# Reordering of the index-query projection tiles and their PSUM banks ahead of the indexer's score loop

A Trainium2 kernel in raw Bass, reviewed for correctness before it was run.

## The reference

~~~python
import math
import jax, jax.numpy as jnp
from jax import lax
import numpy as np
D_MODEL = 1024
BATCH = 1
SEQ = 512
DEPTH = 2
N_MIXERS = 2
N_HEADS = 16
A_LATENT = 128
A_VHEAD = 64
IDX_HEADS = 8
IDX_DIM = 64
TOPK_MAX = 256
Q_BLOCK = 128
B_KV_HEADS = 2
B_HEAD_DIM = 64
WINDOW = 128
D_FF = ((8 * D_MODEL + 3 * 256 - 1) // (3 * 256)) * 256
REL_BUCKETS = 32
REL_MAX_DIST = 128
EPS = 1e-6
A_SIZES = [N_HEADS * A_LATENT, A_LATENT, IDX_HEADS * IDX_DIM, IDX_DIM, IDX_HEADS]
A_IN = sum(A_SIZES)
B_SIZES = [N_HEADS * B_HEAD_DIM, B_KV_HEADS * B_HEAD_DIM, B_KV_HEADS * B_HEAD_DIM]
B_IN = sum(B_SIZES)
N_A_LAYERS = (DEPTH + 1) // 2
N_B_LAYERS = DEPTH // 2
kernel_name = "hybrid_dsa_swa_sink_t5bias_swiglu"
def _split(proj, sizes):
    offs, o = [], 0
    for s in sizes[:-1]:
        o += s
        offs.append(o)
    return jnp.split(proj, offs, axis=-1)
def rms_norm(x, g):
    xf = x.astype(jnp.float32)
    y = xf * lax.rsqrt(jnp.mean(xf * xf, axis=-1, keepdims=True) + EPS)
    return (y * g.astype(jnp.float32)).astype(x.dtype)
def rel_bucket(rel):
    n = jnp.maximum(rel, 0)
    max_exact = REL_BUCKETS // 2
    nf = jnp.maximum(n, max_exact).astype(jnp.float32)
    large = max_exact + (jnp.log(nf / max_exact) / math.log(REL_MAX_DIST / max_exact)
                         * (REL_BUCKETS - max_exact)).astype(jnp.int32)
    large = jnp.minimum(large, REL_BUCKETS - 1)
    return jnp.where(n < max_exact, n, large)
def dsa_mixer(h, w_in, latent_g, w_uv, w_out, rel_bias):
    B, T, _ = h.shape
    H, R = N_HEADS, A_LATENT
    k_sel = min(TOPK_MAX, T // 4)
    nblk = T // Q_BLOCK
    q_lat, c_kv, q_idx, k_idx, w_idx = _split(h @ w_in, A_SIZES)
    q_lat = q_lat.reshape(B, T, H, R)
    q_idx = q_idx.reshape(B, T, IDX_HEADS, IDX_DIM)
    c_kv = rms_norm(c_kv, latent_g)
    w_idx = w_idx * (IDX_HEADS ** -0.5)
    def to_blocks(a):
        return jnp.moveaxis(a.reshape((B, nblk, Q_BLOCK) + a.shape[2:]), 1, 0)
    s_pos = jnp.arange(T)
    def block(args):
        i, qlb, qib, wib = args
        t_pos = i * Q_BLOCK + jnp.arange(Q_BLOCK)
        dots = jnp.einsum('bqjd,bsd->bqjs', qib, k_idx) * (IDX_DIM ** -0.5)
        score = jnp.einsum('bqj,bqjs->bqs', wib, jax.nn.relu(dots)).astype(jnp.float32)
        causal = s_pos[None, :] <= t_pos[:, None]
        score = jnp.where(causal[None], score, -jnp.inf)
        _, idx = lax.top_k(score, k_sel)
        valid = idx <= t_pos[None, :, None]
        kv = jax.vmap(lambda c, ix: c[ix])(c_kv, idx)
        logits = jnp.einsum('bqhr,bqkr->bhqk', qlb, kv).astype(jnp.float32) * (R ** -0.5)
        bias = rel_bias[rel_bucket(t_pos[None, :, None] - idx)]
        logits = logits + jnp.transpose(bias, (0, 3, 1, 2)).astype(jnp.float32)
        logits = jnp.where(valid[:, None], logits, -jnp.inf)
        p = jax.nn.softmax(logits, axis=-1).astype(kv.dtype)
        return jnp.einsum('bhqk,bqkr->bqhr', p, kv)
    o = lax.map(block, (jnp.arange(nblk), to_blocks(q_lat), to_blocks(q_idx), to_blocks(w_idx)))
    o = jnp.moveaxis(o, 0, 1).reshape(B, T, H, R)
    o = jnp.einsum('bthr,hrd->bthd', o, w_uv).reshape(B, T, H * A_VHEAD)
    return o @ w_out
def swa_mixer(h, w_in, b_in, sinks, w_out, b_out, rel_bias):
    B, T, _ = h.shape
    W, G, KV, Dh = WINDOW, N_HEADS // B_KV_HEADS, B_KV_HEADS, B_HEAD_DIM
    nb = T // W
    q, k, v = _split(h @ w_in + b_in, B_SIZES)
    q = q.reshape(B, nb, W, KV, G, Dh)
    k = k.reshape(B, nb, W, KV, Dh)
    v = v.reshape(B, nb, W, KV, Dh)
    def with_prev(a):
        prev = jnp.pad(a, ((0, 0), (1, 0), (0, 0), (0, 0), (0, 0)))[:, :-1]
        return jnp.concatenate([prev, a], axis=2)
    kk, vv = with_prev(k), with_prev(v)
    logits = jnp.einsum('bnqkgd,bnskd->bnkgqs', q, kk).astype(jnp.float32) * (Dh ** -0.5)
    rel = (W + jnp.arange(W))[:, None] - jnp.arange(2 * W)[None, :]
    in_win = (rel >= 0) & (rel < W)
    key_exists = (jnp.arange(nb)[:, None] * W + jnp.arange(2 * W)[None, :] - W) >= 0
    mask = in_win[None] & key_exists[:, None, :]
    bias = rel_bias[rel_bucket(rel)].reshape(W, 2 * W, KV, G)
    logits = logits + jnp.transpose(bias, (2, 3, 0, 1)).astype(jnp.float32)
    logits = jnp.where(mask[None, :, None, None], logits, -jnp.inf)
    sink = jnp.broadcast_to(sinks.reshape(KV, G)[None, None, :, :, None, None].astype(jnp.float32),
                            logits.shape[:-1] + (1,))
    p = jax.nn.softmax(jnp.concatenate([logits, sink], axis=-1), axis=-1)[..., :-1]
    o = jnp.einsum('bnkgqs,bnskd->bnqkgd', p.astype(vv.dtype), vv)
    return o.reshape(B, T, N_HEADS * Dh) @ w_out + b_out
def swiglu(h, w_gate_up, w_down):
    g, u = jnp.split(h @ w_gate_up, 2, axis=-1)
    return (jax.nn.silu(g) * u) @ w_down
def setup_inputs(seed: int = 0) -> dict:
    key = jax.random.key(seed)
    ks = jax.random.split(key, 20)
    f = jnp.float32
    def w(k, shape, fan_in):
        return jax.random.normal(k, shape, f) * (fan_in ** -0.5)
    def gain(k, shape):
        return 1.0 + 0.02 * jax.random.normal(k, shape, f)
    return {
        "x": jax.random.normal(ks[0], (BATCH, SEQ, D_MODEL), f),
        "rel_bias": 0.5 * jax.random.normal(ks[1], (REL_BUCKETS, N_HEADS), f),
        "attn_norm": gain(ks[2], (DEPTH, D_MODEL)),
        "ffn_norm": gain(ks[3], (DEPTH, D_MODEL)),
        "final_norm": gain(ks[4], (D_MODEL,)),
        "a_w_in": w(ks[5], (N_A_LAYERS, D_MODEL, A_IN), D_MODEL),
        "a_latent_norm": gain(ks[6], (N_A_LAYERS, A_LATENT)),
        "a_w_uv": w(ks[7], (N_A_LAYERS, N_HEADS, A_LATENT, A_VHEAD), A_LATENT),
        "a_w_out": w(ks[8], (N_A_LAYERS, N_HEADS * A_VHEAD, D_MODEL), N_HEADS * A_VHEAD),
        "b_w_in": w(ks[9], (N_B_LAYERS, D_MODEL, B_IN), D_MODEL),
        "b_b_in": 0.02 * jax.random.normal(ks[10], (N_B_LAYERS, B_IN), f),
        "b_sinks": 0.5 * jax.random.normal(ks[11], (N_B_LAYERS, N_HEADS), f),
        "b_w_out": w(ks[12], (N_B_LAYERS, N_HEADS * B_HEAD_DIM, D_MODEL), N_HEADS * B_HEAD_DIM),
        "b_b_out": 0.02 * jax.random.normal(ks[13], (N_B_LAYERS, D_MODEL), f),
        "ffn_w_gate_up": w(ks[14], (DEPTH, D_MODEL, 2 * D_FF), D_MODEL),
        "ffn_w_down": w(ks[15], (DEPTH, D_FF, D_MODEL), D_FF),
    }
def reference(x, rel_bias, attn_norm, ffn_norm, final_norm,
              a_w_in, a_latent_norm, a_w_uv, a_w_out,
              b_w_in, b_b_in, b_sinks, b_w_out, b_b_out,
              ffn_w_gate_up, ffn_w_down):
    for layer in range(DEPTH):
        j = layer // N_MIXERS
        h = rms_norm(x, attn_norm[layer])
        if layer % N_MIXERS == 0:
            x = x + dsa_mixer(h, a_w_in[j], a_latent_norm[j], a_w_uv[j], a_w_out[j], rel_bias)
        else:
            x = x + swa_mixer(h, b_w_in[j], b_b_in[j], b_sinks[j], b_w_out[j], b_b_out[j], rel_bias)
        h = rms_norm(x, ffn_norm[layer])
        x = x + swiglu(h, ffn_w_gate_up[layer], ffn_w_down[layer])
    return rms_norm(x, final_norm)
_drawn_inputs = setup_inputs
def setup_inputs(seed=0):
    import zlib
    import numpy as np
    out = dict(_drawn_inputs(seed))
    spreads = {}
    factors = {'ffn_norm': 2.842,
     'final_norm': 8.289,
     'a_latent_norm': 6.796,
     'b_b_in': 21.914,
     'b_sinks': 31.51,
     'b_b_out': 18.451}
    for name, (base, spread) in spreads.items():
        noise = np.random.default_rng([zlib.crc32(name.encode()), seed]).standard_normal(out[name].shape)
        drawn = base * np.exp(spread * noise) if base else spread * noise
        out[name] = __import__('jax').numpy.asarray(drawn.astype(out[name].dtype))
    for name, factor in factors.items():
        out[name] = (out[name] * factor).astype(out[name].dtype)
    return out
~~~

## The kernel before

This version passed the check below.

Parts that the change does not touch are left out, as marked.

~~~python
from contextlib import ExitStack
import numpy as np
import concourse.bass as bass
from concourse import mybir
F32 = mybir.dt.float32
F32R = mybir.dt.float32r
ALU = mybir.AluOpType
ACT = mybir.ActivationFunctionType
P = 128
D = 1024
T = 512
DM = D // P
NB = T // P
FF = 2816
FT = FF // P
H = 16
R = 128
DH = 64
JI = 8
TOPK = 128
BUCKETS, MAX_DIST = 32, 128
EPS = 1e-6
BIG = 1e30
TAKEN = -3e38
A_CKV, A_QI, A_KI = H * R, H * R + R, H * R + R + JI * DH
OFF = [0, P, 3 * P, 6 * P]
CAUSAL = 10 * P
OFFB = [0, P, 3 * P, 5 * P]
WIN = 7 * P
C_ID, C_DUP, C_CAUSAL, C_HOT = 0, P, 2 * P, 3 * P
ROW_A, ROW_B = 640, 384
GLEN = ROW_A + ROW_B
C_END = C_HOT + GLEN
# ... lines 34 to 37 left out
SLOT = 2048
KD = FT // 2
CUT_WIDE, CUT_DOWN = (1024, 2048), (768, KD * P)
# ... lines 41 to 51 left out
SQ_BANK = (4, 5, 7)
B_OUT_BANK = (4, 1, 2, 3, 0, 1, 2, 3)
# ... lines 54 to 70 left out
def trunk(nc, x_in, rel_bias, par_in, a_w_in, a_w_uv, a_w_out, b_w_in, b_sinks, b_w_out,
          w_gate_up, w_down, consts, bias_row, bias_toep, out):
    ctx = ExitStack()
    with ctx:
        def sb(name, shape, dt=F32, where=ctx):
            return where.enter_context(nc.sbuf_tensor(name, shape, dt))
        def sem(name):
            return ctx.enter_context(nc.semaphore(name))
# ... lines 79 to 132 left out
        am.close()
        qi_hi, qi_lo = q_hi[:, 8:12, :], q_lo[:, 8:12, :]
        ki_hi, ki_lo = q_hi[:, 12, :], q_lo[:, 12, :]
        kw = prob0[:, 0:T]
# ... lines 137 to 182 left out
        ps = ctx.enter_context(nc.psum_tensor("ps", [P, 8, T], F32))
# ... lines 184 to 186 left out
        G_ATTN, G_FFN, G_FINAL, B_IN, B_OUT, G_LAT = (0, 8), (16, 24), 32, 40, 50, 58
        GAIN = [G_ATTN[0], G_FFN[0], G_ATTN[1], G_FFN[1]]
# ... lines 189 to 205 left out
        g_mm, g_done, row_out, toep_out = sem("g_mm"), sem("g_done"), sem("row_out"), sem("toep_out")
        kw_done, ki_dup, ki_h, ki_l, w_tr, w_done = (sem(n) for n in
                                                     ("kw_done", "ki_dup", "ki_h", "ki_l", "w_tr", "w_done"))
        qi_h, qi_l = sem("qi_h"), sem("qi_l")
        dots, relu_done, acc_done, acc_zero = sem("dots"), sem("relu_done"), sem("acc_done"), sem("acc_zero")
        craw_done, csq_done, css_sum, cstd_done, crstd_done, cn_done = (
# ... lines 212 to 242 left out
        TAB = 16
# ... lines 244 to 460 left out
            for n in range(S_BO + 2, S_F1 + 2):
                split_lo(n)
            feed_forward(S_F1, S_D1)
        @block.tensor
        def _(pe):
            def mm3(dst, wh, wl, xh, xl, start, stop, **kw):
                nc.tensor.matmul(dst, wh, xh, start=start, stop=False, **kw)
                nc.tensor.matmul(dst, wh, xl, start=False, stop=False, **kw)
                return nc.tensor.matmul(dst, wl, xh, start=False, stop=stop, **kw)
            def mm3_two(dst, wh, wl, xh, xl):
                for w, x, first, end in ((wh, xh, True, False), (wh, xl, False, False), (wl, xh, False, True)):
                    for u in range(2):
                        last = nc.tensor.matmul(dst[u], w[u], x[u], start=first, stop=end)
                return last
            def tile(dst, n, it, col, ncol, rhs_hi, rhs_lo, k0=0, nk=DM, start=True, stop=True):
                second = 0 if S_BQ <= n < S_BO else (CUT_DOWN if nk == KD else CUT_WIDE)[0] // ncol
                for k in range(nk):
                    if col == 0 and k in (0, second):
                        pe.wait_ge(lo_done, 2 * n + 1 + (k >= second) + 4 * it)
                    c = k * ncol + col
                    last = mm3(dst, w_hi[:, n % 2, c:c + P], w_lo[:, n % 2, c:c + P],
                               rhs_hi(k0 + k), rhs_lo(k0 + k), start and k == 0, stop and k == nk - 1)
                last.then_inc(unit_done, 1)
            def first_tiles(dst, n, e, ks=range(DM)):
                for k in ks:
                    if k in (0, CUT_WIDE[0] // 256):
                        pe.wait_ge(lo_done, 2 * n + 1 + (k > 0))
                    pe.wait_ge(xlo_done, DM * e + k + 1)
                    for u in range(2):
                        c = k * 256 + u * P
                        last = mm3(dst[u], w_hi[:, n % 2, c:c + P], w_lo[:, n % 2, c:c + P],
                                   xh(k), xl(k), k == 0, k == DM - 1)
                        if k == DM - 1:
                            last.then_inc(unit_done, 1)
            def xh(k):
                return xs_hi[:, k * T:(k + 1) * T]
            def xl(k):
                return xs_lo[:, k * T:(k + 1) * T]
            def norm_sum(e):
                pe.wait_ge(ss_done, DM * (e + 1))
                nc.tensor.matmul(ps[:, 6, :], ones[:, :], ss[:, :], start=True, stop=True).then_inc(ss_sum, 1)
            def x_turn(half):
                pe.wait_ge(x_in_s[half], 16 * NB)
                for m in range(half * DM // 2, (half + 1) * DM // 2):
                    if m == 6:
                        pe.wait_ge(g_done, 2)
                    for t in range(NB):
                        last = nc.tensor.transpose(ps[:, m, t * P:(t + 1) * P],
                                                   x_tok[:, t, m * P:(m + 1) * P], ident)
                    last.then_inc(x_tr, 1)
            pe.wait_ge(id_in, 16)
            pe.wait_ge(small_in, 16)
            nc.tensor.transpose(ps[:, 7, 0:59], par_rows[:, :], ident[0:59, 0:59]).then_inc(par_t, 1)
            x_turn(0)
            pe.wait_ge(hot_in, 32)
            pe.wait_ge(rel_one, 1)
            pe.wait_ge(par_done, 1)
            nc.tensor.matmul(ps[0:H, 6, :], rel_sb[:, :], hot[:, 0:T], start=True, stop=True).then_inc(g_mm, 1)
            nc.tensor.matmul(ps[0:H, 7, 0:GLEN - T], rel_sb[:, :], hot[:, T:GLEN], start=True, stop=True).then_inc(g_mm, 1)
            x_turn(1)
            pe.wait_ge(x_new, 2)
            first_tiles((ps[:, 0, :], ps[:, 1, :]), 0, 0)
            pe.wait_ge(x_new, 4)
            tile(ps[:, 2, :], 1, 0, 0, 256, xh, xl)
            pe.wait_ge(set_up, 3)
            norm_sum(0)
            tile(ps[:, 3, :], 1, 0, P, 256, xh, xl)
            pe.wait_ge(kw_done, 2)
            pe.wait_ge(tab_in, TAB)
            nc.tensor.matmul(ps[:, 4, :], dup, kw[0:DH, :], start=True, stop=True).then_inc(ki_dup, 1)
            for i in range(1, NB):
                last = nc.tensor.transpose(ps[:, 7, i * JI:(i + 1) * JI], kw[DH:DH + JI, i * P:(i + 1) * P],
                                           ident[DH:DH + JI, DH:DH + JI])
            last.then_inc(w_tr, 1)
            pe.wait_ge(craw_done, 1)
            tile(ps[:, 0, :], 2, 0, 0, 256, xh, xl)
            tile(ps[:, 1, :], 2, 0, P, 256, xh, xl)
            pe.wait_ge(ki_l, 1)
            for i in range(1, NB):
                h = i - 1
                n = S_A2 + h // 2
                pe.wait_ge(qa_done, h + 1)
                pe.wait_ge(lo_done, 2 * n + 2)
                def dots_two(j):
                    d = h * JI + j
                    if d >= 4:
                        pe.wait_ge(relu_done, d - 2)
                    else:
                        pe.wait_ge(qi_l, d + 2)
                    r = (slice(0, DH), slice(DH, P))
                    n_keys = (i + 1) * P
                    mm3_two([ps[:, (d + u + 2) % 4, 0:n_keys] for u in range(2)],
                            [qi_hi[q, j // 2, i * P:(i + 1) * P] for q in r],
                            [qi_lo[q, j // 2, i * P:(i + 1) * P] for q in r],
                            [ki_hi[q, 0:n_keys] for q in r], [ki_lo[q, 0:n_keys] for q in r]).then_inc(dots, 2)
                def query(ks):
                    for k in ks:
                        c = k * 256 + (h % 2) * P
                        last = mm3(ps[:, 4 + h % 2, :], w_hi[:, n % 2, c:c + P], w_lo[:, n % 2, c:c + P],
                                   xh(k), xl(k), k == 0, k == DM - 1)
                    return last
                lead = 2 if i == 1 else 0
                if lead:
                    query(range(0, lead))
                dots_two(0)
                dots_two(2)
                query(range(lead, 4 + lead // 2))
                dots_two(4)
                dots_two(6)
                query(range(4 + lead // 2, DM)).then_inc(unit_done, 1)
            pe.wait_ge(csq_done, 1)
            nc.tensor.matmul(ps[:, 6, :], ones[:, :], sq[:, 0, :], start=True, stop=True).then_inc(css_sum, 1)
            pe.wait_ge(relu_done, 3 * JI)
            pe.wait_ge(qa_done, 4)
            tile(ps[:, 3, :], S_A2 + 1, 0, P, 256, xh, xl)
            def q_tile(v, i):
                pe.wait_ge(qa_done, 4 * i + v + 3)
                tile(ps[:, v, :], S_A2 + 2 + v // 2, i, (v % 2) * P, 256, xh, xl)
            with pe.Fori(0, 2) as i:
                for v in range(4):
                    q_tile(v, i)
            for v in range(3):
                q_tile(v, 2)
            def out_first(s0, hi, lo, done, ks, per=1):
                for k in ks:
                    pe.wait_ge(done, per * (k + 1))
                    pe.wait_ge(lo_done, 2 * s0 + 2)
                    for u in range(2):
                        c = k * 256 + u * P
                        last = mm3(ps[:, u, :], w_hi[:, s0 % 2, c:c + P], w_lo[:, s0 % 2, c:c + P],
                                   hi[:, k, :], lo[:, k, :], k == 0, k == DM - 1)
                        if k == DM - 1:
                            last.then_inc(unit_done, 1)
            def out_rest(s0, e, hi, lo, m0=2):
                for m in range(m0, DM):
                    if m >= 4:
                        pe.wait_ge(x_new, DM * e + m - 3)
                    tile(ps[:, m % 4, :], s0 + m // 2, 0, (m % 2) * P, 256,
                         lambda k: hi[:, k, :], lambda k: lo[:, k, :])
            def values(j):
                s, h0 = j % 4, 8 * (j // 4)
                if j == 0:
                    pe.wait_ge(cT_l, 1)
                    pe.wait_ge(uvl_done, 1)
                if j >= 4:
                    pe.wait_ge(av_l, j - 3)
                mm3(ps[:, 4 + s, :], cT_hi[:, s * P:(s + 1) * P], cT_lo[:, s * P:(s + 1) * P],
                    uv_hi[:, h0:h0 + 8, :], uv_lo[:, h0:h0 + 8, :], True, True).then_inc(av_mm, 1)
            def logits(k):
                if k == 0:
                    pe.wait_ge(cT_l, 1)
                    pe.wait_ge(qa_done, H + 1)
                    pe.wait_ge(id_done, 1)
                    pe.wait_ge(mask_done, 3)
                pe.wait_ge(ql_done, k + 1)
                for b, rows in enumerate(((0, 1), (2,), (3,))):
# ... lines 617 to 671 left out
            def feed_forward(layer, e, s_gu, s_d):
                def ff_tile(j, it=0):
                    for v in range(2):
                        if j >= 2:
                            pe.wait_ge((gate_done, up_done)[v], FT * layer + j - 1 + 2 * it)
                        tile(ps[:, 2 * (j % 2) + v, :], s_gu + j, it, v * P, 256, xh, xl)
                pe.wait_ge(x_new, DM * e + 6)
                first_tiles((ps[:, 0, :], ps[:, 1, :]), s_gu, e)
# ... lines 680 to 684 left out
                def down_tile(m, it):
                    pe.wait_ge(x_new, DM * (e + 1) + m - 1 + 2 * it)
                    for c in range(2):
                        pe.wait_ge(al_done, FT * layer + KD * (c + 1))
                        tile(ps[:, 4 + m % 2, :], s_d + 2 * m + c, 2 * it, 0, P,
                             lambda k: act_hi[:, k, :], lambda k: act_lo[:, k, :],
                             k0=c * KD, nk=KD, start=c == 0, stop=c == 1)
# ... lines 692 to 715 left out
            for u in range(2):
                tile(ps[:, 2 + u, :], S_BQ, 0, u * P, 256, xh, xl)
            pe.wait_ge(kvb_done, 2)
            for s in range(NB):
                last = nc.tensor.transpose(ps[:, 7, s * P:(s + 1) * P], kv[:, 1, s * P:(s + 1) * P], ident)
            last.then_inc(v_tr, 1)
            def b_project(u, ks):
# ... lines 723 to 726 left out
                for k in ks:
                    c = k * 256 + (u % 2) * P
                    last = mm3(ps[:, 4, :], w_hi[:, n % 2, c:c + P], w_lo[:, n % 2, c:c + P],
                               xh(k), xl(k), k == 0, k == DM - 1)
                if ks[-1] == DM - 1:
                    last.then_inc(unit_done, 1)
# ... lines 733 to 838 left out
        def _(act):
            def split_hi(n, it=0, after=0):
                for half in range(2):
                    split_half(n, half, it, after)
            def split_half(n, half, it=0, after=0):
                if half == 0 and n == 0:
                    act.wait_ge(raw_fore, 32)
                elif half == 0 or n == 0:
                    act.wait_ge(raw_full[n % 2], 32 * (n // 2 + 1) + 32 * it)
                    if n >= 2:
                        act.wait_ge(unit_done, after)
                nc.scalar.copy(pieces(w_hi, n)[half], pieces(raw, n)[half]).then_inc(hi_done, 1)
            def split_after(m, it=0):
                split_hi(m + 2, it, units_through(m) + (1 if is_down(m) else 2) * 2 * it)
            def new_x(e, m, par, gain=None):
                c = DM * e + m
                n0 = held(act, c + 1)
                n1 = held(act, c - 1)
                act.wait_ge(tab_in, TAB)
                act.wait_ge(x_new, n0)
                if gain is not None:
                    nc.scalar.activation(xs_hi_m(m), x[:, m, :], ACT.Copy,
                                         scale=params[:, bass.ds(gain + m, 1)]).then_inc(xhi_done, 1)
                if e > 0 or m >= 2:
                    act.wait_ge(tab_in, TAB)
                    act.wait_ge(ss_done, n1)
                nc.scalar.activation(sq[:, par, :], x[:, m, :], ACT.Square).then_inc(sq_done, 1)
            def xs_hi_m(m):
                return xs_hi[:, bass.ds(m * T, T)]
            def norm(e):
                act.wait_ge(ss_sum, e + 1)
                nc.scalar.activation(std[:, :], ps[:, 6, :], ACT.Sqrt, bias=eps[:, 0:1], scale=1.0 / D)\
                    .then_inc(std_done, 1)
            def load_table(func):
                nc.scalar.activation(spare[:, 0:1], eps[:, :], func)
            act.dma_start(par_rows[:, :], par_in).then_inc(small_in, 16)
            for half in range(2):
                c = slice(half * T, (half + 1) * T)
                for t in (1, 3):
                    act.dma_start(x_tok[:, t, c], x_in[0, t * P:(t + 1) * P, c]).then_inc(x_in_s[half], 16)
                if half == 0:
                    act.dma_start(hot[:, :], consts[0:BUCKETS + 1, C_HOT:C_END]).then_inc(hot_in, 16)
                    act.dma_start(rel_sb[0:BUCKETS, :], rel_bias).then_inc(hot_in, 16)
            act.wait_ge(set_up, 4)
            load_table(ACT.Sqrt)
            act.wait_ge(par_done, 1)
            for m in range(DM):
                act.wait_ge(x_tr, m + 1)
                nc.scalar.activation(xs_hi_m(m), ps[:, m, :], ACT.Copy,
                                     scale=params[:, GAIN[0] + m:GAIN[0] + m + 1]).then_inc(xhi_done, 1)
                if m in (1, 5):
                    split_half(0, m // 4)
            split_hi(1)
            for m in range(DM):
                act.wait_ge(x_new, DM if m < 3 else m + 1)
                if m >= 3:
                    act.wait_ge(ss_done, m - 2)
                nc.scalar.activation(ps[:, SQ_BANK[m % 3], :], x[:, m, :], ACT.Square).then_inc(sq_done, 1)
            split_after(0)
            norm(0)
            act.wait_ge(ki_dup, 1)
            nc.scalar.copy(ki_hi, ps[:, 4, :]).then_inc(ki_h, 1)
            for u in range(2):
                act.wait_ge(unit_done, u + 3)
                nc.scalar.copy(qi_hi[:, u, :], ps[:, 2 + u, :]).then_inc(qi_h, 1)
            split_after(1)
            for u in range(2):
                act.wait_ge(unit_done, u + 5)
                nc.scalar.copy(qi_hi[:, 2 + u, :], ps[:, u, :]).then_inc(qi_h, 1)
            split_after(2)
            def q_head(h):
                act.wait_ge(qa_done, h + 3)
                nc.scalar.copy(q_hi[:, h, :], q_new[h % 2]).then_inc(qh_done, 1)
            act.wait_ge(craw_done, 1)
            act.wait_ge(ss_done, DM)
            nc.scalar.activation(sq[:, 0, :], c_raw, ACT.Square).then_inc(csq_done, 1)
            for i in range(1, NB):
                for j in range(JI):
                    d = (i - 1) * JI + j
                    act.wait_ge(dots, d + 1)
                    if d >= 4:
                        act.wait_ge(acc_done, d - 3)
                    nc.scalar.activation(relu[:, d % 4, 0:(i + 1) * P], ps[:, (d + 2) % 4, 0:(i + 1) * P],
                                         ACT.Relu).then_inc(relu_done, 1)
                if i == 2:
                    split_after(S_A2)
                    q_head(0)
            q_head(1)
            act.wait_ge(css_sum, 1)
            nc.scalar.activation(std[:, :], ps[:, 6, :], ACT.Sqrt, bias=eps[:, 0:1], scale=1.0 / R)\
                .then_inc(cstd_done, 1)
            load_table(ACT.Exp)
            act.wait_ge(cn_done, 1)
            nc.scalar.copy(cT_hi[:, :], c_nrm).then_inc(cT_h, 1)
            act.wait_ge(uv_full, 16)
            act.wait_ge(acc_done, 3 * JI)
            nc.scalar.copy(uv_hi[:, :, :], uv_raw[:, :, :]).then_inc(uvh_done, 1)
            act.wait_ge(id_in, 16)
            nc.scalar.copy(ident_r[:, :], ident).then_inc(id_done, 1)
            q_head(2)
            for i in range(5):
                split_after(S_A2 + 1 + i)
                q_head(2 * i + 3)
                q_head(2 * i + 4)
            for h in range(13, H - 1):
                q_head(h)
            def value_hi(j):
                s, h0 = j % 4, 8 * (j // 4)
                act.wait_ge(av_mm, j + 1)
                nc.scalar.copy(v_slot(w_hi, h0, s), ps[:, 4 + s, :]).then_inc(av_h, 1)
            def split_late(n, half, heads):
                act.wait_ge(raw_full[n % 2], 32 * (n // 2 + 1))
                act.wait_ge(o_done, heads)
                nc.scalar.copy(pieces(w_hi, n)[half], pieces(raw, n)[half]).then_inc(hi_done, 1)
            def turned_hi(h):
                par = h % 2
                for t, (b, c0, n) in enumerate(((2, 7 * P, 3 * P), (1, 4 * P, 3 * P), (0, 0, 4 * P))):
                    act.wait_ge(pt_done, 3 * h + t + 1)
                    if h >= 2 and t == 0:
                        act.wait_ge(o_done, h - 1)
                    nc.scalar.copy(pt_hi[:, par, c0:c0 + n], ps[:, 3 + b, 0:n]).then_inc(pth_done, 1)
            def exponents(k):
                par = k % 2
                for i in range(NB):
                    at = prob[par][:, OFF[i]:OFF[i] + (i + 1) * P]
                    act.wait_ge(neg_done, 4 * k + i + 1)
                    nc.scalar.activation(at, at, ACT.Exp, bias=low[:, par, i:i + 1], scale=-1.0,
                                         accum_out=rsum[:, par, i:i + 1]).then_inc(exp_done, 1)
            def heads_hi(h):
                act.wait_ge(o_done, h + 1)
                nc.scalar.copy(oT_hi[own(h), h // 2, :], ps[own(h), 6 + h % 2, :]).then_inc(oTh_done, 1)
            for j in range(4):
                value_hi(j)
            exponents(0)
            exponents(1)
            q_head(H - 1)
# ... lines 975 to 993 left out
            def feed_forward(layer, e, s_gu, s_d):
                norm(e)
                load_table(ACT.Silu)
                def ff_tile(j, it=0):
# ... lines 998 to 1003 left out
                    act.wait_ge(glu_done, n0)
                    nc.scalar.copy(act_hi[:, j + 2 * it, :], glu[:, j % 2, :]).then_inc(ah_done, 1)
                with act.Fori(0, (FT - 2) // 2) as i:
                    ff_tile(0, i)
# ... lines 1008 to 1033 left out
                else:
                    nc.scalar.copy(spare[:, 1:2], eps[:, :]).then_inc(y_copied, 2)
                    down_tile(0)
                    down_tile(1)
# ... lines 1038 to 1042 left out
            def y_copy(m, par):
                n0 = held(act, m + 1)
                act.wait_ge(tab_in, TAB)
                act.wait_ge(y_tr, n0)
                nc.scalar.copy(y_tok[:, :, bass.ds(m * P, P)],
                               ps[:, par, :].rearrange("p (t c) -> p t c", t=NB)).then_inc(y_copied, 1)
            load_table(ACT.Sqrt)
# ... lines 1050 to 1058 left out
            act.wait_ge(kvb_done, 1)
            nc.scalar.copy(bk_hi[:, :], kv[:, 0, :]).then_inc(bkh_done, 1)
            act.wait_ge(nqb_done, 1)
            def b_q(j):
# ... lines 1063 to 1072 left out
            for a in range(2):
                nc.scalar.copy(v_hi[:, a, :, a * DH:(a + 1) * DH],
                               ps[:, 7, :].rearrange("p (s c) -> p s c", s=NB)[:, :, a * DH:(a + 1) * DH])\
                    .then_inc(vh_done, 1)
            act.wait_ge(sink_in, 16)
            def b_heads_hi(h):
                act.wait_ge(bo_done, h + 1)
                nc.scalar.copy(bo_hi[:, h, :], ps[:, 7, :]).then_inc(boh_done, 1)
            def b_turned_hi(h, a):
                for b, n in enumerate((4 * P, 3 * P)):
                    act.wait_ge(bpt_done, 4 * h + 2 * a + b + 1)
                    if h >= 2:
                        act.wait_ge(bo_done, h - 1)
                    nc.scalar.copy(bpt_hi[:, h % 2, a, b * 4 * P:b * 4 * P + n], ps[:, 5 + b, 0:n]).then_inc(bpth_done, 1)
            def b_exponents(k, a):
                par, j = k % 2, k + a * (H // 2)
# ... lines 1089 to 1117 left out
            act.wait_ge(ss_sum, 5)
            nc.scalar.activation(std[:, 0:NB], ps[:, 6, 0:NB], ACT.Sqrt, bias=eps[:, 0:1], scale=1.0 / D)\
                .then_inc(std_done, 1)
            y_copy(DM - 1, 1)
            act.wait_ge(rstd_done, 5)
            act.wait_ge(y_copied, DM + 2)
            for t in (1, 3):
                nc.scalar.activation(y_tok[:, t, :], y_tok[:, t, :], ACT.Copy, scale=rstd[:, t:t + 1])\
                    .then_inc(y_out[1], 1)
        @block.vector
        def _(dve):
            def lo_part(dst, src, hi, done):
                nc.vector.tensor_tensor(dst, src, hi, ALU.subtract).then_inc(done, 1)
            def new_x(e, m, par, gain=None):
                c = DM * e + m
                if gain is not None:
                    dve.wait_ge(xhi_done, c + 1)
                    nc.vector.scalar_tensor_tensor(xs_lo[:, bass.ds(m * T, T)], x[:, m, :],
                                                   params[:, bass.ds(gain + m, 1)],
                                                   xs_hi[:, bass.ds(m * T, T)].bitcast(F32),
                                                   ALU.mult, ALU.subtract).then_inc(xlo_done, 1)
                dve.wait_ge(sq_done, c + 1)
                if not (isinstance(c, int) and c == 0):
                    dve.wait_ge(ss_done, c)
                nc.vector.tensor_tensor(ss[:, :], ss[:, :], sq[:, par, :], ALU.add).then_inc(ss_done, 1)
            def norm(e):
                dve.wait_ge(std_done, e + 1)
                nc.vector.reciprocal(rstd[:, :], std[:, :]).then_inc(rstd_done, 1)
                nc.vector.memset(ss[:, :], 0.0).then_inc(ss_zero, 1)
                dve.wait_ge(rstd_done, e + 1)
                dve.wait_ge(ss_zero, e + 1)
            nc.vector.memset(rel_sb[BUCKETS:BUCKETS + 1, :], 1.0).then_inc(rel_one, 1)
            nc.vector.memset(rsum[:, :, :], 0.0).then_inc(qa_done, 2)
            nc.vector.memset(top8[:, :, :], 0.0).then_inc(topk, 1)
            dve.wait_ge(par_t, 1)
            nc.vector.tensor_copy(params[:, :], ps[:, 7, 0:59]).then_inc(par_done, 1)
            dve.wait_ge(par_done, 1)
            for m in range(DM):
                dve.wait_ge(xhi_done, m + 1)
                nc.vector.scalar_tensor_tensor(xs_lo[:, m * T:(m + 1) * T], ps[:, m, :],
                                               params[:, GAIN[0] + m:GAIN[0] + m + 1],
                                               xs_hi[:, m * T:(m + 1) * T].bitcast(F32),
                                               ALU.mult, ALU.subtract).then_inc(xlo_done, 1)
                nc.vector.tensor_copy(x[:, m, :], ps[:, m, :]).then_inc(x_new, 1)
                if m == 1:
                    dve.wait_ge(g_mm, 2)
                    nc.vector.tensor_copy(g_sb[:, 0:T], ps[0:H, 6, :]).then_inc(g_done, 1)
                    nc.vector.tensor_copy(g_sb[:, T:GLEN], ps[0:H, 7, 0:GLEN - T]).then_inc(g_done, 1)
            dve.wait_ge(set_up, 3)
            for m in range(DM):
                dve.wait_ge(sq_done, m + 1)
                if m:
                    dve.wait_ge(ss_done, m)
                nc.vector.tensor_tensor(ss[:, :], ss[:, :], ps[:, SQ_BANK[m % 3], :], ALU.add).then_inc(ss_done, 1)
            norm(0)
            dve.wait_ge(unit_done, 1)
            nc.vector.tensor_tensor(kw[0:DH, :], ps[0:DH, 0, :], rstd[0:DH, :], ALU.mult).then_inc(kw_done, 1)
            nc.vector.tensor_copy(kw[DH:DH + JI, :], ps[DH:DH + JI, 0, :]).then_inc(kw_done, 1)
            dve.wait_ge(unit_done, 2)
            nc.vector.tensor_tensor(c_raw, ps[:, 1, :], rstd[:, :], ALU.mult).then_inc(craw_done, 1)
            dve.wait_ge(ki_h, 1)
            lo_part(ki_lo, ps[:, 4, :], ki_hi.bitcast(F32), ki_l)
            dve.wait_ge(w_tr, 1)
            nc.vector.tensor_copy(w_col[:, :, :].rearrange("p i j -> p (i j)"), ps[:, 7, JI:4 * JI])\
                .then_inc(w_done, 1)
            for u in range(4):
                dve.wait_ge(qi_h, u + 1)
                lo_part(qi_lo[:, u, :], ps[:, (2, 3, 0, 1)[u], :], qi_hi[:, u, :].bitcast(F32), qi_l)
            def q_scale(h, bank, par):
                dve.wait_ge(unit_done, U_A2 + 1 + h)
                if not (isinstance(h, int) and h < 2):
                    dve.wait_ge(ql_done, h - 1)
                nc.vector.scalar_tensor_tensor(q_new[par], ps[:, bank, :], -float(R) ** -0.5, rstd[:, :],
                                               ALU.mult, ALU.mult).then_inc(qa_done, 1)
            def topk_round(r):
                for i in range(1, NB):
                    n0 = held(dve, 6 * r + 1)
                    dve.wait_ge(acc_done, 3 * JI)
                    dve.wait_ge(topk, n0)
                    nc.vector.max(top8[:, i - 1, :], work[:, OFF[i] - P:OFF[i] - P + (i + 1) * P])\
                        .then_inc(topk, 1)
                for i in range(1, NB):
                    row = work[:, OFF[i] - P:OFF[i] - P + (i + 1) * P]
                    n0 = held(dve, 6 * r + 1 + i)
                    dve.wait_ge(acc_done, 3 * JI)
                    dve.wait_ge(topk, n0)
                    nc.vector.match_replace(out=row, in_to_replace=top8[:, i - 1, :], in_values=row,
                                            imm_value=TAKEN).then_inc(topk, 1)
            dve.wait_ge(w_done, 1)
            dve.wait_ge(acc_zero, 3)
            for i in range(1, NB):
                n = (i + 1) * P
                row = work[:, OFF[i] - P:OFF[i] - P + n]
                for j in range(JI):
                    d = (i - 1) * JI + j
                    dve.wait_ge(relu_done, d + 1)
                    if j:
                        dve.wait_ge(acc_done, d)
                    nc.vector.scalar_tensor_tensor(row, relu[:, d % 4, 0:n], w_col[:, i - 1, j:j + 1], row,
                                                   ALU.mult, ALU.add).then_inc(acc_done, 1)
                q_scale(i - 1, 4 + (i - 1) % 2, (i - 1) % 2)
            dve.wait_ge(cstd_done, 1)
            nc.vector.reciprocal(std[:, :], std[:, :]).then_inc(crstd_done, 1)
            dve.wait_ge(crstd_done, 1)
            nc.vector.scalar_tensor_tensor(c_nrm, c_raw, params[:, G_LAT:G_LAT + 1], std[:, :],
                                           ALU.mult, ALU.mult).then_inc(cn_done, 1)
            dve.wait_ge(cT_h, 1)
            lo_part(cT_lo[:, :], c_nrm, cT_hi[:, :].bitcast(F32), cT_l)
            for r in range(4):
                topk_round(r)
            q_scale(3, 3, 1)
            with dve.Fori(0, 2) as it:
                for v in range(4):
                    topk_round(4 * it + v + 4)
                    q_scale(4 * it + v + 4, v, v % 2)
            topk_round(12)
            q_scale(12, 0, 0)
            topk_round(13)
            topk_round(14)
            q_scale(13, 1, 1)
            topk_round(15)
            q_scale(14, 2, 0)
            dve.wait_ge(topk, 6 * TOPK // 8 + 1)
            for i in range(1, NB):
                n = (i + 1) * P
                nc.vector.tensor_scalar(mask[:, OFF[i] - P:OFF[i] - P + n], work[:, OFF[i] - P:OFF[i] - P + n],
                                        TAKEN / 2, BIG, ALU.is_ge, ALU.mult).then_inc(mask_done, 1)
            def lowest(k):
                par = k % 2
                if k == 0:
                    dve.wait_ge(ql_done, H - 1)
                dve.wait_ge(toep_full[par], 16 * (k // 2 + 1))
                for i in range(NB):
                    n = (i + 1) * P
                    b, c0 = ((0, 0), (0, P), (1, 0), (2, 0))[i]
# ... lines 1253 to 1257 left out
            def value_lo(j):
                s, h0 = j % 4, 8 * (j // 4)
                dve.wait_ge(av_h, j + 1)
                lo_part(v_slot(w_lo, h0, s), ps[:, 4 + s, :], v_slot(w_hi, h0, s).bitcast(F32), av_l)
            def turned_lo(h):
                par = h % 2
                for t, (b, c0, n) in enumerate(((2, 7 * P, 3 * P), (1, 4 * P, 3 * P), (0, 0, 4 * P))):
                    dve.wait_ge(pth_done, 3 * h + t + 1)
                    lo_part(pt_lo[:, par, c0:c0 + n], ps[:, 3 + b, 0:n],
                            pt_hi[:, par, c0:c0 + n].bitcast(F32), ptl_done)
            def heads_lo(h):
                dve.wait_ge(oTh_done, h + 1)
                lo_part(oT_lo[own(h), h // 2, :], ps[own(h), 6 + h % 2, :],
                        oT_hi[own(h), h // 2, :].bitcast(F32), oTl_done)
            def invert(h):
# ... lines 1273 to 1351 left out
            dve.wait_ge(bkh_done, 1)
            lo_part(bk_lo[:, :], kv[:, 0, :], bk_hi[:, :].bitcast(F32), bkl_done)
            def b_scale(u):
                dve.wait_ge(unit_done, U_BQ + 1 + u)
# ... lines 1356 to 1372 left out
            for a in range(2):
                lo_part(v_lo[:, a, :, a * DH:(a + 1) * DH],
                        ps[:, 7, :].rearrange("p (s c) -> p s c", s=NB)[:, :, a * DH:(a + 1) * DH],
                        v_hi[:, a, :, a * DH:(a + 1) * DH].bitcast(F32), vl_done)
            def b_heads_lo(h):
                dve.wait_ge(boh_done, h + 1)
                lo_part(bo_lo[:, h, :], ps[:, 7, :], bo_hi[:, h, :].bitcast(F32), bol_done)
            def b_invert(k):
                par = k % 2
# ... lines 1382 to 1387 left out
            def b_turned_lo(h, a):
                for b, n in enumerate((4 * P, 3 * P)):
                    c0 = b * 4 * P
                    dve.wait_ge(bpth_done, 4 * h + 2 * a + b + 1)
                    lo_part(bpt_lo[:, h % 2, a, c0:c0 + n], ps[:, 5 + b, 0:n],
                            bpt_hi[:, h % 2, a, c0:c0 + n].bitcast(F32), bptl_done)
            def b_lowest(k, a):
# ... lines 1395 to 1437 left out
_INS = ['x', 'rel_bias', 'parameter_rows', 'a_w_in', 'a_w_uv', 'a_w_out', 'b_w_in', 'b_sinks', 'b_w_out',
# ... lines 1439 to 1443 left out
def kernel(**inputs):
# ... lines 1445 to 1450 left out
    for name in _INS:
        a = np.ascontiguousarray(inputs[name])
        arrays[f"in_{name}"] = a
        args.append(nc.dram_tensor(f"in_{name}", a.shape, F32, kind="ExternalInput").ap())
    arrays["in_tables"] = tables()
    args.append(nc.dram_tensor("in_tables", (P, C_END), F32, kind="ExternalInput").ap())
    args.append(nc.dram_tensor("bias_row", (H, GLEN), F32, kind="Internal").ap())
    args.append(nc.dram_tensor("bias_toep", (H, P, T), F32, kind="Internal").ap())
    args.append(nc.dram_tensor("out_x", (1, T, D), F32, kind="ExternalOutput").ap())
# ... lines 1460 to 1463 left out
~~~

## The change

The tensor engine used to idle after the first norm sum, waiting for the vector engine to produce `kw`. The change moves the first tile of weight unit 2 into that gap by sending it to bank 5, and puts the second tile in bank 0. The scalar and vector engines read the index queries from the new banks. The wait for the low part of the index keys moves from before the score loop into `dots_two`, where the keys are first read, so the leading query matmuls can start sooner.

~~~diff
--- before.py
+++ after.py
@@ -524,19 +524,18 @@
             tile(ps[:, 2, :], 1, 0, 0, 256, xh, xl)
             pe.wait_ge(set_up, 3)
             norm_sum(0)
             tile(ps[:, 3, :], 1, 0, P, 256, xh, xl)
+            tile(ps[:, 5, :], 2, 0, 0, 256, xh, xl)
             pe.wait_ge(kw_done, 2)
             pe.wait_ge(tab_in, TAB)
             nc.tensor.matmul(ps[:, 4, :], dup, kw[0:DH, :], start=True, stop=True).then_inc(ki_dup, 1)
             for i in range(1, NB):
                 last = nc.tensor.transpose(ps[:, 7, i * JI:(i + 1) * JI], kw[DH:DH + JI, i * P:(i + 1) * P],
                                            ident[DH:DH + JI, DH:DH + JI])
             last.then_inc(w_tr, 1)
             pe.wait_ge(craw_done, 1)
-            tile(ps[:, 0, :], 2, 0, 0, 256, xh, xl)
-            tile(ps[:, 1, :], 2, 0, P, 256, xh, xl)
-            pe.wait_ge(ki_l, 1)
+            tile(ps[:, 0, :], 2, 0, P, 256, xh, xl)
             for i in range(1, NB):
                 h = i - 1
                 n = S_A2 + h // 2
                 pe.wait_ge(qa_done, h + 1)
@@ -545,8 +544,9 @@
                     d = h * JI + j
                     if d >= 4:
                         pe.wait_ge(relu_done, d - 2)
                     else:
+                        pe.wait_ge(ki_l, 1)
                         pe.wait_ge(qi_l, d + 2)
                     r = (slice(0, DH), slice(DH, P))
                     n_keys = (i + 1) * P
                     mm3_two([ps[:, (d + u + 2) % 4, 0:n_keys] for u in range(2)],
@@ -903,9 +903,9 @@
                 nc.scalar.copy(qi_hi[:, u, :], ps[:, 2 + u, :]).then_inc(qi_h, 1)
             split_after(1)
             for u in range(2):
                 act.wait_ge(unit_done, u + 5)
-                nc.scalar.copy(qi_hi[:, 2 + u, :], ps[:, u, :]).then_inc(qi_h, 1)
+                nc.scalar.copy(qi_hi[:, 2 + u, :], ps[:, (5, 0)[u], :]).then_inc(qi_h, 1)
             split_after(2)
             def q_head(h):
                 act.wait_ge(qa_done, h + 3)
                 nc.scalar.copy(q_hi[:, h, :], q_new[h % 2]).then_inc(qh_done, 1)
@@ -1181,9 +1181,9 @@
             nc.vector.tensor_copy(w_col[:, :, :].rearrange("p i j -> p (i j)"), ps[:, 7, JI:4 * JI])\
                 .then_inc(w_done, 1)
             for u in range(4):
                 dve.wait_ge(qi_h, u + 1)
-                lo_part(qi_lo[:, u, :], ps[:, (2, 3, 0, 1)[u], :], qi_hi[:, u, :].bitcast(F32), qi_l)
+                lo_part(qi_lo[:, u, :], ps[:, (2, 3, 5, 0)[u], :], qi_hi[:, u, :].bitcast(F32), qi_l)
             def q_scale(h, bank, par):
                 dve.wait_ge(unit_done, U_A2 + 1 + h)
                 if not (isinstance(h, int) and h < 2):
                     dve.wait_ge(ql_done, h - 1)
~~~

## The check

The check is the build for the chip, then a run in the instruction-level simulator with its race detector on. The run must end, and the outputs must be finite and agree with the reference within bounds. The ways it can end:

A. it passes
B. a data race: two accesses to the same memory (SBUF, PSUM or DRAM) that nothing orders, a PSUM bank conflict among them
C. a semaphore race: a wait that different increments can meet, or an increment or clear that is not ordered with a wait and can change what the wait sees
D. deadlock or hang: instructions wait on each other for ever, whether the build finds the cycle, the simulator stops, or the run times out
E. NaN or inf turns up in an output or on the way
F. wrong values: finite, but they differ from the reference by more than the check allows
G. a read of memory that was never written or still holds another tile's data, or an access out of bounds
H. the build refuses the kernel: no space, an operand or instruction that the hardware rules do not allow, or a check of the builder such as low-precision accumulation
I. the chip stops the program with an error

## The review, before the run

**Bank 5, first new use.** The scalar engine's squares used it through `SQ_BANK = (4, 5, 7)`, last at m = 7. The vector engine reads that square before raising `ss_done` to 8. `norm_sum(0)` waits for `ss_done` at `DM * (e + 1)` = 8, and the new `tile(ps[:, 5, :], 2, ...)` follows it in PE order. Safe.

**Bank 5, next use.** `query` with h = 1 writes it in trip i = 2. By then `dots_two(2)` of trip 1 has waited for `qi_l` ≥ 4. Each `qi_lo` follows its `qi_hi` copy through `qi_h`, so both readers of bank 5 are finished. Safe.

**Bank 0.** `kw` is read out of it under `kw_done`, and PE waits for `kw_done` 2 before the tile with column P. The dots that reuse bank 0 start at d = 2 and wait for `qi_l` 4. Safe.

**Bank 1.** `c_raw` is its only reader, and `craw_done` is still awaited before the dots of d = 2 write it. Safe.

**Counts.** `unit_done` goes 1, 2 (unit 0), 3, 4 (banks 2, 3), 5 (bank 5), 6 (bank 0). The scalar engine waits for `u + 5` and reads `(5, 0)[u]`. The vector engine reads `(2, 3, 5, 0)[u]`. These agree. `split_after(1)` needs 4 and `split_after(2)` needs 6, both still reached in the same order.

**Deadlock.** The early tile needs `lo_done` 5 and 6. The scalar engine issues `split_after(0)` before `norm(0)`, and it needs only `unit_done` 2 and the raw weights. No cycle appears in the visible code; the engine running `split_lo` is partly hidden.

**The index keys.** Both halves are now awaited where they are read: `pe.wait_ge(ki_l, 1)` precedes `mm3_two` for d < 4, and later dots follow in PE order. The SBUF read of `ki_lo` is safe.

**Bank 4 deserves the least trust.** The `dup` matmul writes bank 4. The scalar engine reads it into `ki_hi`, then the vector engine reads it again in `lo_part(ki_lo, ps[:, 4, :], ...)`, which raises `ki_l`. The removed wait before the loop protected more than `ki_lo`: it also said that bank 4 had been drained.

In trip i = 1, h = 0 and `lead = 2`, so `query(range(0, lead))` runs before `dots_two(0)`. It writes `ps[:, 4 + h % 2, :]`, which is bank 4, with `start` set at k = 0. The `ki_l` wait now comes after this write.

The remaining waits do not replace it:
- `qa_done` ≥ 1 is already met by the opening `memset(rsum)`, which adds 2.
- `craw_done` is raised by the vector engine before it reaches `ki_lo`.
- `lo_done` ≥ 8 (S_A2 = 3) depends on `split_hi(3)`. The scalar engine issues that after its own `ki_hi` copy and two `qi_hi` copies, so the scalar read is ordered. Those steps wait on `ki_dup`, `unit_done` and `raw_full`, none of which the vector engine raises after `ki_lo`.

So the vector engine's read of bank 4 and PE's overwrite have no ordering edge in the code shown. In time they probably lie apart: splitting unit 3 takes longer than one 512-column subtract. A detector that follows semaphores should still report the pair. On the chip, the Trainium skill's "PSUM — Partial Sum Buffer" says a TensorE write beside a VectorE read of one bank and quadrant raises a collision error and spoils the read.

An edge could exist only if hidden code before `split_lo(3)` waits on `ki_l` or a later vector event, which is unlikely.

**Numerics and shapes.** The same matmuls run on the same operands; only banks and order differ.

Chances: A 0.12, B 0.82, C 0.01, D 0.02, E 0.005, F 0.01, G 0.005, H 0.005, I 0.005.

Forecast: B.

## The result

The version failed with a data race.

~~~text
PsumBankConflict: PSUM bank conflict (core 0): PE WRITE(ps) and the earlier DVE READ(ps) both use PSUM bank 4, partitions 0-31, and nothing orders them: the earlier instruction is DVE instruction #36 and engine PE is only synchronized with DVE instructions through #35. Two engines may not access one 2048-byte PSUM bank within the same 32-partition quadrant at the same time, reads included and whether or not their bytes overlap (here partitions 0-127 on DVE and 0-127 on PE): the bank is one single-ported RAM per partition and the hardware does not arbitrate. On trn2 the NEFF runs to completion and NRT reports TRAINIUM_NC_ERROR_TYPE_PSUM_COLLISION (NRT_EXEC_COMPLETED_WITH_ERR, code 1004), a colliding read can return corrupted data and a colliding Activation or DVE write is mostly dropped; measured for every pairing of a PE write, an Activation read or write and a DVE read or write in one block, clean across quadrants and across banks. Order the two with a semaphore wait, or put them on different banks. (neuron-cc's scheduler fences such pairs, in a pass concourse does not run; Tile serializes the accesses to each PSUM bank.)
Prior Instruction I-6232 : DVE TensorTensor wait:S[ki_h]>=1 out=[dt.float32r@q_lo_set+6144:[[8192, 128], [1, 512]]] in=[dt.float32@ps_set+2048:[[4096, 128], [1, 512]], dt.float32@q_hi_set+6144:[[8192, 128], [1, 512]]] op=AluOpType.subtract  update:S[ki_l]++1
Current Instruction I-1050 :  PE Matmult wait:S[lo_done]>=8 out=[dt.float32@ps_set+2048:[[4096, 128], [1, 512]]] in=[dt.float32r@xs_hi_set:[[4096, 128], [1, 512]], dt.float32r@w_hi_set+2048:[[4096, 128], [1, 128]]] start_tensor_calc=True stop_tensor_calc=False tile_size=(128, 128) tile_position=(0, 0) 
~~~

## The repair

A later version passed the same check. Against the failing version:

~~~diff
--- before.py
+++ after.py
@@ -529,29 +529,29 @@
             pe.wait_ge(kw_done, 2)
             pe.wait_ge(tab_in, TAB)
             nc.tensor.matmul(ps[:, 4, :], dup, kw[0:DH, :], start=True, stop=True).then_inc(ki_dup, 1)
             for i in range(1, NB):
                 last = nc.tensor.transpose(ps[:, 7, i * JI:(i + 1) * JI], kw[DH:DH + JI, i * P:(i + 1) * P],
                                            ident[DH:DH + JI, DH:DH + JI])
             last.then_inc(w_tr, 1)
             pe.wait_ge(craw_done, 1)
             tile(ps[:, 0, :], 2, 0, P, 256, xh, xl)
+            pe.wait_ge(ki_l, 1)
             for i in range(1, NB):
                 h = i - 1
                 n = S_A2 + h // 2
                 pe.wait_ge(qa_done, h + 1)
                 pe.wait_ge(lo_done, 2 * n + 2)
                 def dots_two(j):
                     d = h * JI + j
                     if d >= 4:
                         pe.wait_ge(relu_done, d - 2)
                     else:
-                        pe.wait_ge(ki_l, 1)
                         pe.wait_ge(qi_l, d + 2)
                     r = (slice(0, DH), slice(DH, P))
                     n_keys = (i + 1) * P
                     mm3_two([ps[:, (d + u + 2) % 4, 0:n_keys] for u in range(2)],
                             [qi_hi[q, j // 2, i * P:(i + 1) * P] for q in r],
                             [qi_lo[q, j // 2, i * P:(i + 1) * P] for q in r],
                             [ki_hi[q, 0:n_keys] for q in r], [ki_lo[q, 0:n_keys] for q in r]).then_inc(dots, 2)
                 def query(ks):
                     for k in ks:
~~~

## Which parts matter

Each of these was run through the same check:

- only the part of the repair at lines 538 to 538 (from `for i in range(1, NB):`) of the failing version: passed the check
- only the part of the repair at lines 548 to 548 (from `pe.wait_ge(ki_l, 1)`) of the failing version: failed with a data race, as before

## Why

The fault is that `pe.wait_ge(ki_l, 1)` moved from before the score loop into `dots_two`, while a write to bank 4 stayed ahead of the wait's new place.

**What uses bank 4.** The `dup` matmul fills `ps[:, 4, :]`. The scalar engine copies it into `ki_hi` and raises `ki_h`. The vector engine then reads the bank again in `lo_part(ki_lo, ps[:, 4, :], ki_hi.bitcast(F32), ki_l)`. The increment of `ki_l` therefore says two things: `ki_lo` is written, and bank 4's last reader has finished.

**What the tensor engine does.** In the trip i = 1, h is 0 and `lead = 2 if i == 1 else 0` gives 2. So `query(range(0, lead))` comes before `dots_two(0)`. Its destination `ps[:, 4 + h % 2, :]` is bank 4, with `start` set at k = 0. In the failing version the `ki_l` wait is first met in `dots_two(0)`, after these matmuls.

**How the message matches.**
- The prior instruction waits for `S[ki_h]>=1` and updates `S[ki_l]++1`. It reads `ps_set+2048`, which is 4 × 512 elements, the start of bank 4. It writes `q_lo_set+6144`, which is 12 × 512, the slice `q_lo[:, 12, :]` that is `ki_lo`.
- The current instruction waits for `S[lo_done]>=8`. That is `2 * n + 2` with n = 3, so h is 0 or 1, and bank 4 (`4 + h % 2`) makes it 0. It writes `ps_set+2048` with `start_tensor_calc=True`, the k = 0 matmul of the leading query.
- Counting the vector engine's instructions from 1 gives three memsets, the `params` copy, 18 for the eight tiles and the two `g_sb` copies, eight sums, two in `norm(0)`, two for `kw`, then `c_raw` as 35 and `ki_lo` as 36. The tool says PE is synchronized through #35 and the earlier instruction is #36. The last edge PE holds from the vector engine is `pe.wait_ge(craw_done, 1)`, one instruction short.

The other waits do not fill the gap. `qa_done` ≥ 1 is met by the early `memset(rsum[:, :, :], 0.0).then_inc(qa_done, 2)`. The tool's own statement shows that `lo_done` ≥ 8 carries no edge from `ki_lo`, although the code of `split_lo` is left out.

**The repair.** The line that cures the fault is the restored `pe.wait_ge(ki_l, 1)` before the score loop; alone it passed. It is a real cure: PE cannot issue the leading query until the instruction that reads bank 4 has completed. It covers the scalar engine's read too, because `ki_lo` itself waits for `ki_h`.

Removing the wait from `dots_two` is no part of the cure. That part alone failed with a data race, as before, and once the earlier wait is back the inner one is redundant.

The rest of the change stays in the passing version: the early tile in bank 5, the second tile in bank 0, and the new bank lists on the scalar and vector engines. What is given up is letting the leading query start before `ki_lo` is done. Sending that query to a bank with no pending reader is another possibility, not run.

The evidence does not settle whether the two accesses would overlap in time, nor what the run would have computed had the checker not stopped it.

## On a chip

It can do harm on a chip, since nothing orders the two: the Trainium skill's "PSUM — Partial Sum Buffer" says a TensorE write at the same time as a VectorE read of one bank and quadrant raises `PSUM_COLLISION` and mostly gives the reader wrong data. If the matmul landed before the subtract, `ki_lo` would be computed from query sums instead of the keys; this follows from the code. Whether the two meet on a given run depends on timing that nothing shown measures.

## The review in hindsight

The review forecast B and named the exact pair: the vector engine's read of bank 4 in `ki_lo` and the leading query's write. The deciding step was asking what the moved wait had guarded besides the operand it is named after: "it also said that bank 4 had been drained."

It then went through the waits still standing between the `dup` matmul and the write. Noting that `craw_done` is raised before `ki_lo` is precisely the tool's gap between #35 and #36.

The remark that the accesses "probably lie apart" in time was a guess that no run tested, though it did not carry the forecast. The doubt left over `split_lo` was fair, since that code is left out.

## What to carry to other kernels

When a wait is moved later, list everything its increment had proved: the data written by the incrementing instruction, the buffers that instruction had finished reading, and whatever was ordered before it. Then check every read and write between the wait's old place and its new one against that list, including a prologue that runs only in one trip. Where two engines read the same quadrants of a PSUM bank in turn, those quadrants are not free until both have finished, so the next matmul into them must be ordered after both reads; an edge from an earlier instruction on the same engine is not enough.
